# A change to a kernel

A Trainium2 kernel in raw Bass. Each change is traced through the code before it is run; then its result is given, and at the end why.

## The inputs

From the reference program:

~~~python
D_MODEL = 1024
BATCH = 1
SEQ = 128
DEPTH = 2
DEC_BATCH = 1
DEC_SEQ = 512
PAST_LEN = 128
GRID_W = 64
D_MIX = D_MODEL
D_ATTN = D_MIX // 2
D_CONV = D_MIX - D_ATTN
N_HEADS = 4
HEAD_DIM = D_ATTN // (2 * N_HEADS)
V_DIM = 2 * HEAD_DIM
CONV_W = 3
D_FF = 2816
ROPE_BASE = 10000.0
EPS = 1e-6
Q_BLOCK = 128
N_MOD = 6
D_IN = 3 * D_ATTN + 3 * D_CONV
SPLITS = (D_ATTN, 2 * D_ATTN, 3 * D_ATTN, 3 * D_ATTN + D_CONV, 3 * D_ATTN + 2 * D_CONV)
kernel_name = 'hybrid_diffattn_shortconv_dit_step'
_drawn_inputs = setup_inputs
def setup_inputs(seed: int = 0) -> dict:
    key = jax.random.key(seed)
    ks = jax.random.split(key, 24)
    f32 = jnp.float32
    nrm = lambda k, shape, s: jax.random.normal(k, shape, f32) * s
    return {
        'x_prompt': nrm(ks[0], (BATCH, SEQ, D_MODEL), 1.0),
        'x_sample': nrm(ks[1], (DEC_BATCH, DEC_SEQ, D_MODEL), 1.0),
        'cache_k': nrm(ks[2], (DEC_BATCH, DEPTH, PAST_LEN, N_HEADS, 2, HEAD_DIM), 1.0),
        'cache_v': nrm(ks[3], (DEC_BATCH, DEPTH, PAST_LEN, N_HEADS, V_DIM), 1.0),
        'c': nrm(ks[4], (DEC_BATCH, D_MODEL), 1.0),
        'c_ctx': nrm(ks[5], (D_MODEL,), 1.0),
        'w_mod': nrm(ks[6], (DEPTH, D_MODEL, N_MOD * D_MODEL), D_MODEL ** -0.5),
        'b_mod': nrm(ks[7], (DEPTH, N_MOD * D_MODEL), 0.02),
        'norm1_g': 1.0 + nrm(ks[8], (DEPTH, D_MODEL), 0.02),
        'w_in': nrm(ks[9], (DEPTH, D_MODEL, D_IN), D_MODEL ** -0.5),
        'q_norm_g': 1.0 + nrm(ks[10], (DEPTH, HEAD_DIM), 0.02),
        'k_norm_g': 1.0 + nrm(ks[11], (DEPTH, HEAD_DIM), 0.02),
        'lambda_q1': nrm(ks[12], (DEPTH, HEAD_DIM), 0.1),
        'lambda_k1': nrm(ks[13], (DEPTH, HEAD_DIM), 0.1),
        'lambda_q2': nrm(ks[14], (DEPTH, HEAD_DIM), 0.1),
        'lambda_k2': nrm(ks[15], (DEPTH, HEAD_DIM), 0.1),
        'subln_g': 1.0 + nrm(ks[16], (DEPTH, V_DIM), 0.02),
        'conv_w': nrm(ks[17], (DEPTH, CONV_W, D_CONV), CONV_W ** -0.5),
        'conv_norm_g': 1.0 + nrm(ks[18], (DEPTH, D_CONV), 0.02),
        'w_out': nrm(ks[19], (DEPTH, D_MIX, D_MODEL), D_MIX ** -0.5),
        'norm2_g': 1.0 + nrm(ks[20], (DEPTH, D_MODEL), 0.02),
        'w_up': nrm(ks[21], (DEPTH, D_MODEL, 2 * D_FF), D_MODEL ** -0.5),
        'ffn_conv_w': nrm(ks[22], (DEPTH, CONV_W, 2 * D_FF), CONV_W ** -0.5),
        'w_down': nrm(ks[23], (DEPTH, D_FF, D_MODEL), D_FF ** -0.5),
    }
def setup_inputs(seed=0):
    import zlib
    import numpy as np
    out = dict(_drawn_inputs(seed))
    spreads = {}
    factors = {'norm1_g': 2.932,
     'q_norm_g': 8.0,
     'lambda_q1': 3.171,
     'lambda_q2': 4.166,
     'lambda_k2': 5.615,
     'subln_g': 6.35,
     'conv_norm_g': 5.401,
     'norm2_g': 3.163}
    for name, (base, spread) in spreads.items():
        noise = np.random.default_rng([zlib.crc32(name.encode()), seed]).standard_normal(out[name].shape)
        drawn = base * np.exp(spread * noise) if base else spread * noise
        out[name] = __import__('jax').numpy.asarray(drawn.astype(out[name].dtype))
    for name, factor in factors.items():
        out[name] = (out[name] * factor).astype(out[name].dtype)
    return out
~~~

## The kernel

This version passes the check below. Parts that the changes do not touch are left out, as marked.

~~~python
import math
from contextlib import ExitStack
import concourse.bass as bass
import numpy as np
from concourse import mybir
F32 = mybir.dt.float32
F32R = mybir.dt.float32r
ALU = mybir.AluOpType
ACT = mybir.ActivationFunctionType
AX = mybir.AxisListType
ds = bass.ds
P = 128
D = 1024
KT = D // P
DEPTH = 2
# ... lines 16 to 27 left out
NT = len(TOK_TILES)
# ... lines 29 to 32 left out
B_RMS = [(5, 6), (5, 6), (3, 4)]
B_SUM, C_SUM = 6, 400
# ... lines 35 to 46 left out
CHUNKS = [6, 6, 5, 5]
# ... lines 48 to 62 left out
LAST = DEPTH - 1
POOL_FULL = 2
GAP_A = [10] * LAST + [6]
def load_order(l):
    order = []
    for n in range(2, N_SPLIT):
# ... lines 69 to 73 left out
        elif l < LAST and n >= O_U + 2:
            order.append(("pair", n - O_U + 4))
    if l < LAST:
# ... lines 77 to 79 left out
def pair_home(l, h):
    if h == GAP_A[l] + 1:
        return "x"
    return "t" if h >= 6 and h % 2 == 0 else "p"
def pair_landed(l, h):
    homes = [(i, j) for i in range(DEPTH) for j in range(2, GAP_A[i] + 2) if pair_home(i, j) == pair_home(l, h)]
# ... lines 86 to 97 left out
def down_banks(c, m):
    last = bank_set(s_gates(c)[-1])
    other = BANKS[1 - last][0:2]
    return [other, (2, 5), BANKS[last][0:2]][m % 3]
# ... lines 102 to 123 left out
HALVES = 24
N_SMALL = 8
N_ROWS = 10
# ... lines 127 to 133 stand in the diff
    return 2 if l is not None and h == GAP_A[l] + 1 else MOD_BANK
def sum_bank(l, h):
    return 4 if l and h == 1 else mod_bank(l, h)
LAM_INIT = [0.8 - 0.6 * math.exp(-0.3 * i) for i in range(DEPTH)]
def hybrid_step(nc, x_prompt, x_sample, cache_k, cache_v, c_sample, c_ctx, w_mod, b_mod, norm1_g, w_in, q_norm_g,
# ... lines 139 to 141 left out
    with ctx:
        def sb(name, shape, dt=F32, scope=None):
            return (scope or ctx).enter_context(nc.sbuf_tensor(name, shape, dt))
        def sem(name):
            return ctx.enter_context(nc.semaphore(name))
# ... lines 147 to 151 left out
        w_hi = sb("w_hi", [P, 2, SLOT], F32R)
        w_lo = sb("w_lo", [P, 2, SLOT], F32R)
        rms5 = sb("rms5", [P, NT])
# ... lines 155 to 161 stand in the diff
        junk = sb("junk", [P, VD])
        rope = sb("rope", [P, 2, 4, HD])
        vecs = sb("vecs", [P, DEPTH, V_N])
# ... lines 165 to 249 left out
        ps = ctx.enter_context(nc.psum_tensor("ps", [P, 8, 512], F32))
# ... lines 251 to 278 left out
                                                       sem("setup_read"))
        lam_ready, lam_exp, cT_ready = sem("lam_ready"), sem("lam_exp"), sem("cT_ready")
        xT_full, xT_read = sem("xT_full"), sem("xT_read")
# ... lines 282 to 288 stand in the diff
                             "qkT_full", "qkT_read", "v_ready"))
        nk_out = sem("nk_out")
        conv_full, cg_read, xb_read = sem("conv_full"), sem("cg_read"), sem("xb_read")
# ... lines 292 to 294 left out
        orms_ready, on_ready, oT_full, oT_hi, oT_read, mix_ready = (
            sem(s) for s in ("orms_ready", "on_ready", "oT_full", "oT_hi", "oT_read", "mix_ready"))
# ... lines 297 to 332 left out
        def _(sp):
            def load(b, src, t0, tiles, cols, width):
                hf = tiles // 2
                dst = raw[:, b, 0:tiles * width].rearrange("p (t n) -> p t n", n=width)
                for s in range(2):
                    sp.dma_start(dst[:, s * hf:(s + 1) * hf, :],
                                 src[:, ds(t0 + s * hf, hf), ds(cols, width)]).then_inc(raw_full[b], 16)
# ... lines 340 to 344 left out
            sp.dma_start(ident[:, :], ident_in).then_inc(id_in, 16)
# ... lines 346 to 369 left out
            for l in range(DEPTH):
# ... lines 371 to 487 left out
                def down_block(c, q):
                    last = s_gates(c)[-1]
                    if q == 0:
                        sp.wait_ge(up_lo[1], su(l, last) + 1)
                        for b in (2, 4):
                            sp.wait_ge(sum_full[b], summed(l, last))
                        sp.wait_ge(sum5_ready, su(l, last) + 1)
                    elif q == 1:
                        sp.wait_ge(up_lo[3], su(l, last) + 1)
# ... lines 497 to 506 left out
                if l < LAST:
# ... lines 508 to 519 left out
        def _(pool):
# ... lines 521 to 534 left out
            for l in range(DEPTH):
# ... lines 536 to 547 left out
                def add_block(dst, src, which):
                    pool.dma_start(raw_f[:, BLK * dst:BLK * (dst + 1)], raw_f[:, BLK * src:BLK * (src + 1)],
                                   accum_op=ALU.add).then_inc(sum_full[which], 16)
                def first_sum(g):
                    a22, b = a22_block(g), s1_block(g)
                    pool.wait_ge(blk_full[a22], loaded(l, g, a22))
# ... lines 554 to 560 stand in the diff
                    pool.wait_ge(xr_ready, KT * l + k + 1)
                    part = hfull[:, k, C_PROMPT:C_PROMPT + SEQ]
                    nc.gpsimd.tensor_scalar(part, part, gain[:, k, 0:1], modv[:, 3, k, 0:1], ALU.mult, ALU.add
                                            ).then_inc(hp_ready, 1)
                first_sum(FIRST)
                for g in S_GATES:
# ... lines 567 to 575 left out
                    nc.gpsimd.tensor_tensor(b5, b5, b2, ALU.add).then_inc(sum5_ready, 1)
# ... lines 577 to 589 left out
        def _(pe):
            mm = nc.tensor.matmul
            homes = {"p": (mod_p, modp_full), "t": (mod_t, modt_full), "x": (mod_x, modx_full)}
            def gemm(out, b, kt, width, col, mov_hi, mov_lo):
                wh = w_hi[:, b, 0:kt * width].rearrange("p (t n) -> p t n", n=width)
                wl = w_lo[:, b, 0:kt * width].rearrange("p (t n) -> p t n", n=width)
                for k in range(kt):
                    mm(out, wh[:, k, col:col + P], mov_hi(k), start=k == 0, stop=False)
                    mm(out, wh[:, k, col:col + P], mov_lo(k), start=False, stop=False)
                    ins = mm(out, wl[:, k, col:col + P], mov_hi(k), start=False, stop=k == kt - 1)
                return ins
            def mod_sum(l, h, u, b):
                if b in homes:
                    buf, full = homes[b]
                    pe.wait_ge(full, pair_landed(l, h))
                    wu = buf[:, u, :].rearrange("p (t n) -> p t n", n=UC)
                    if b != "x" and u == 0:
                        pe.wait_ge(mod_ready, MOD_LAYER_G * l + h + MOD_PRE_G)
                elif b == "q":
                    pe.wait_ge(modq_full[2 * h + u], 16 * (l + 1))
                    wu = mod_q[:, 2 * h + u, :].rearrange("p (t n) -> p t n", n=UC)
                    if u == 0 and not (l and h):
                        pe.wait_ge(mod_ready, MOD_LAYER_G * l + h + MOD_PRE_G)
                else:
                    if h and u == 0:
                        pe.wait_ge(mod_ready, h)
                    pe.wait_ge(pre_full[h + 4 * u], 32)
                    wu = pre_unit(h + 4 * u).rearrange("p (t n) -> p t n", n=UC)
                for part in range(2):
                    for q in range(4):
                        k = 4 * part + q
                        ins = mm(ps[QUAD * q:QUAD * (q + 1), sum_bank(l, h), u * UC:(u + 1) * UC], cT[:, k, :],
                                 wu[:, k, :], start=part == 0, stop=part == 1)
                ins.then_inc(mod_used, 1)
            def mod_turn(l, h):
                if l is None:
                    pe.wait_ge(row_read, h + 1)
                else:
                    pe.wait_ge(row_read, MOD_LAYER_G * l + h + (MOD_PRE_G + 1))
                if l and h == 1:
                    pe.wait_ge(mod_ready, MOD_LAYER_G * l + MOD_PRE_G + 1)
                for t in range(4):
                    ins = nc.tensor.transpose(ps[:, mod_bank(l, h), t * P:(t + 1) * P],
                                              mod_row[:, t * P:(t + 1) * P], ident[:, :])
                ins.then_inc(modT_full, 1)
# ... lines 635 to 640 stand in the diff
                        pe.wait_ge(sq_ready, 16 * l + KT * (1 + which // 2))
                    for t in range(NT):
                        c0 = C_SUM + NT * last + t
                        ins = mm(ps[:, B_SUM, c0:c0 + 1], part[:, TOK_TILES[t]:TOK_TILES[t] + P], ones[:, 0:1],
                                 start=True, stop=True)
                ins.then_inc(stat_full, 1)
            def spread(l, which, t0=0, t1=NT):
# ... lines 648 to 657 stand in the diff
            pe.sem_inc(unit_done[1], 1)
            pe.sem_inc(stat_full, 1)
            def turn_out(j):
# ... lines 661 to 665 left out
                for s in range(4):
                    ins = nc.tensor.transpose(ps[:, YT_BANKS[j], s * P:(s + 1) * P],
                                              x[:, 4 * kh + s, TOK_TILES[t]:TOK_TILES[t] + P], ident[:, :])
                ins.then_inc(yT_full, 1)
            def pre_sum(h):
                for u in range(2):
                    mod_sum(None, h, u, None)
            def x_sample(ks):
                for k in ks:
# ... lines 675 to 677 left out
                    for t in range(4):
                        ins = nc.tensor.transpose(ps[:, bank, t * P:(t + 1) * P], xin[:, 1 + t, k * P:(k + 1) * P],
                                                  ident[:, :])
                    ins.then_inc(xT_full, 1)
            def idle_products(n):
                for _ in range(n):
                    mm(ps[:, 6, 0:P], ones[:, :], ones[:, :], start=True, stop=True)
# ... lines 685 to 688 left out
            for j in range(2):
                for t in range(4):
                    ins = nc.tensor.transpose(ps[:, j, t * P:(t + 1) * P],
                                              xin[:, 0, (4 * j + t) * P:(4 * j + t + 1) * P], ident[:, :])
# ... lines 693 to 697 left out
            nc.tensor.transpose(ps[:, 7, 0:P], crow[:, :], ident[:, :]).then_inc(setup_full, 1)
# ... lines 699 to 704 left out
            for l in range(DEPTH):
                for r in range(3):
                    ins = nc.tensor.transpose(ps[:, 5 + l, r * P:(r + 1) * P], vrow[:, l, r, :], ident[:, :])
                ins.then_inc(setup_full, 1)
            pe.wait_ge(xT_read, 2 + 5)
            mm(ps[:, 1, 0:256], ones[0:1, :], brow[0:1, 512:768], start=True, stop=True)
            mm(ps[:, 0, :], ones[0:1, :], brow[0:1, 0:512], start=True, stop=True).then_inc(setup_full, 1)
# ... lines 712 to 718 left out
            for l in range(DEPTH):
# ... lines 720 to 840 left out
                def qk_scores(i):
# ... lines 842 to 846 left out
                    if t == 0:
                        for s in range(2):
                            ins = mm(scores[:, s * N_KEY:s * N_KEY + SEQ],
# ... lines 850 to 855 left out
                    for j, parts in enumerate((((512, N_KEY), (384, N_KEY)), ((0, 512), (0, 384)))):
                        for n, (ql, kl) in enumerate(((0, 0), (0, 1), (1, 0))):
                            for s, (a, e) in enumerate(parts):
                                if s and j and n == 0:
                                    pe.wait_ge(bank3_first, (ROUNDS - NH) * l + (hd * (NT - 1) + t))
                                ins = mm(scores[:, s * N_KEY + a:s * N_KEY + e],
# ... lines 862 to 868 left out
                def transposes(i):
# ... lines 870 to 872 left out
                    for j in range(len(key_tiles(i))):
                        ins = nc.tensor.transpose(probsT[:, j * P:(j + 1) * P], probs[:, i % 2, 0, j * P:(j + 1) * P],
                                                  ident[:, :])
                    ins.then_inc(aT_full, 1)
                def pv(i):
# ... lines 878 to 883 left out
                    for j, kt in enumerate(tiles):
                        ins = mm(ps[:, 7, 0:VD], aT[:, j * P:(j + 1) * P], v[:, kt, hd * VD:(hd + 1) * VD],
# ... lines 886 to 889 left out
                for i in range(HALVES):
                    conv_half(i)
                    if i == 0:
                        mod_turn(l, 5)
# ... lines 894 to 896 left out
                    if 2 <= i < ROUNDS + 2:
                        pv(i - 2)
                    if 1 <= i < ROUNDS + 1:
# ... lines 900 to 911 stand in the diff
                                  for half in (w_hi, w_lo))
                        out = ps[:, 2 * j + h, 0:HALF]
                        for k in range(k0, k1):
                            if n == 0 and j == 0 and k >= 4:
                                pe.wait_ge(mix_ready, MIXN * l + (4 * h + k - 3))
                            hh, hl = (part[:, k, h * HALF:(h + 1) * HALF] for part in (h_hi, h_lo))
                            mm(out, wh[:, k, :], hh, start=k == 0, stop=False)
                            mm(out, wh[:, k, :], hl, start=False, stop=False)
                            ins = mm(out, wl[:, k, :], hh, start=False, stop=k == KT - 1)
                        if k1 == KT and h:
                            ins.then_inc(unit_done[b] if j else out_full, 1)
                    if n == 0:
# ... lines 924 to 931 stand in the diff
                        for h in range(2):
                            chain(0, h, 4)
                            chain(1, h, 4)
                    else:
                        for j in range(2):
                            pe.wait_ge(x_ready, 16 * l + (2 * n + j + 7))
                            chain(j, 0)
                            if l < LAST:
                                if n == 1 and j == 0:
                                    pair_sum(6)
                                elif n > 1 and j == 0:
# ... lines 943 to 948 stand in the diff
                                    mod_turn(l, 6)
                                elif n == 1:
                                    pair_sum(7)
                pe.wait_ge(o_read, ROUNDS * l + ROUNDS)
# ... lines 953 to 962 stand in the diff
                    mod_sum(l, GAP_A[l] + 1, u, "x")
                def gate_tile(g, k):
                    wh, wl = (half[:, g, :].rearrange("p (s t n) -> p s t n", s=2, n=P) for half in (w_hi, w_lo))
                    for s in range(2):
                        for h in range(2):
                            out = ps[:, B_GATE[g][s][h], 0:HALF]
                            hh, hl = (half[:, k % KH, (B21 if k >= KH else B11) + h, :] for half in (hc_hi, hc_lo))
                            mm(out, wh[:, s, k, :], hh, start=k == 0, stop=False)
                            mm(out, wh[:, s, k, :], hl, start=False, stop=False)
                            ins = mm(out, wl[:, s, k, :], hh, start=False, stop=k == KT - 1)
                    return ins
                pe.wait_ge(split_full[0], usable(l, G_U))
                for k in range(KT):
                    pe.wait_ge(h2_ready, KT * l + k + 1)
                    ins = gate_tile(0, k)
                    if k == 1:
                        mod_turn(l, GAP_A[l])
                    elif k == 4:
                        mod_turn(l, GAP_A[l] + 1)
                ins.then_inc(unit_done[0], 1)
                pe.wait_ge(split_full[1], usable(l, G_U + 1))
                pe.wait_ge(mod_ready, MOD_LAYER_G * l + (MOD_PRE_G + GAP_A[l] + 2))
# ... lines 985 to 987 left out
                def product(b, part, bank, first):
                    out = ps[:, bank, 0:HALF]
                    hh, hl, slot = (hc_hi, hc_lo, part) if part < T1 else (ht_hi, ht_lo, part - T1)
                    for k in range(KH):
                        c0 = BLK * b + P * k
                        mm(out, whi_f[:, c0:c0 + P], hh[:, k, slot, :], start=first and k == 0, stop=False,
                           skip_group_check=not first)
                        mm(out, whi_f[:, c0:c0 + P], hl[:, k, slot, :], start=False, stop=False,
                           skip_group_check=not first)
                        ins = mm(out, wlo_f[:, c0:c0 + P], hh[:, k, slot, :], start=False, stop=k == KH - 1,
# ... lines 998 to 1083 left out
        def _(act):
# ... lines 1085 to 1123 left out
            def rms_of(l, which, scale):
                act.wait_ge(sum_ready, 3 * l + (1 + which))
                A(rms5[:, :], rms5[:, :], ACT.Sqrt, bias=eps[:, :], scale=scale).then_inc(rms_ready, 1)
# ... lines 1127 to 1146 left out
            for l in range(DEPTH):
# ... lines 1148 to 1191 left out
                def item(p, t):
# ... lines 1193 to 1197 left out
                    A(sq[:, 0:D_ATTN], ps[:, t, :], ACT.Square).then_inc(qsq_ready, 1)
# ... lines 1199 to 1209 left out
                for p in range(3):
# ... lines 1211 to 1217 left out
                    for t in range(2 if p == 0 else 0, NT):
# ... lines 1219 to 1226 left out
                        if p < 2:
                            item(p, t)
                            continue
# ... lines 1230 to 1241 left out
                for i in range(HALVES):
# ... lines 1243 to 1276 left out
                    if 2 <= i < ROUNDS + 2:
                        if r == ROUNDS - 1:
                            act.drain()
                            A(ssq_o[:, :], ssq_o[:, :], ACT.Sqrt, bias=eps[:, :], scale=1.0 / VD
                              ).then_inc(orms_ready, 1)
                for t in range(NT):
                    c0 = TOK_TILES[t]
# ... lines 1284 to 1290 stand in the diff
                    for k in range(4):
                        act.wait_ge(tmp_ready, NORMED * l + (NORM1 + 4 * h + k + 1))
                        for c0, n, hf, p0, s in PIECES:
                            if hf == h:
                                ins = A(h_hi[:, 4 + k, c0:c0 + n], tmp_h[:, k, p0:p0 + n], ACT.Copy)
                        ins.then_inc(hh_ready, 1)
                def square(k, i=None):
                    act.wait_ge(x_ready, at(16 * l + (KT + k + 1), i, 2))
                    kx = at(k % KT * T, i, 2 * T)
                    A(sq[:, :], xf[:, ds(kx, T)] if i is not None else xf[:, kx:kx + T], ACT.Square
                      ).then_inc(sq_ready, 1)
                for n in range(4):
                    square(2 * n)
                    if l < LAST:
# ... lines 1305 to 1323 left out
                for k in range(KT):
                    h_full(k)
                    h_high(k)
                    if k == 4:
                        act.wait_ge(modT_full, MOD_LAYER_G * l + (MOD_PRE_G + GAP_A[l] + 1))
                        rows(l, GAP_A[l] + 1)
# ... lines 1330 to 1420 left out
                for c in range(len(CHUNKS)):
# ... lines 1422 to 1451 left out
                    last = CH0[c] + CHUNKS[c] - 1
# ... lines 1453 to 1484 left out
        def _(dve):
            V = nc.vector
            def first_post(h):
                dve.wait_ge(modT_full, h + 1)
                turned = ps[:, MOD_BANK, :].rearrange("p (v t q m) -> p v t m q", v=2, q=4, m=QUAD)
                for vec in range(2):
                    V.tensor_reduce(modv[:, vec, 2 * h:2 * h + 2, :], turned[:, vec, :, 0:2, :], axis=AX.X, op=ALU.add)
                dve.drain()
                bias = vecs[:, 0, V_BMOD:V_BMOD + 2 * KT].rearrange("p (v k) -> p v k", v=2)
                V.tensor_tensor(modv[:, 0:2, 2 * h:2 * h + 2, :], modv[:, 0:2, 2 * h:2 * h + 2, :],
                                bias[:, :, 2 * h:2 * h + 2].unsqueeze(3).broadcast_to([P, 2, 2, 2]), ALU.add
                                ).then_inc(mod_ready, 1)
            def mod_post(l, h):
                dve.wait_ge(modT_full, MOD_LAYER_G * l + (MOD_PRE_G + h + 1))
                vec = (h // 2 + 2) % NMOD
                c0 = vec * KT + 4 * (h % 2)
                if h < 8:
                    bias = vecs[:, l, V_BMOD + c0:V_BMOD + c0 + 4]
                else:
                    bias = vecs[:, l + 1, V_BMOD + c0:V_BMOD + c0 + 4]
                half = modv[:, vec, 4 * (h % 2):4 * (h % 2) + 4, :]
                V.tensor_reduce(half, ps[:, mod_bank(l, h), :].rearrange("p (t q m) -> p t m q", q=4, m=QUAD)[
                    :, :, 0:2, :], axis=AX.X, op=ALU.add)
                dve.drain()
                V.tensor_tensor(half, half, bias.unsqueeze(2).broadcast_to([P, 4, 2]), ALU.add
                                ).then_inc(mod_ready, 1)
            V.memset(crow[:, :], 0.0)
            V.memset(ones[:, :], 1.0)
            dve.drain()
# ... lines 1514 to 1518 left out
            dve.drain()
# ... lines 1520 to 1530 left out
            for k in range(KT):
                dve.wait_ge(xT_full, k + 3)
                V.tensor_copy(x[:, k, C_SAMPLE:C_SAMPLE + DEC], ps[:, (2 + k) % 5, :]).then_inc(xT_read, 1)
                if k == 2:
# ... lines 1535 to 1537 left out
                    dve.drain()
                    dve.sem_inc(cT_ready, 1)
                elif k == KT - 2:
                    dve.wait_ge(halves_ready, 1)
                    V.tensor_tensor(rms5[:, :], rms5[:, :], rms5b[:, :], ALU.add).then_inc(sum_ready, 1)
            dve.wait_ge(setup_full, 2)
            V.tensor_copy(vecs[:, 0, :], ps[:, 5, 0:V_N])
# ... lines 1545 to 1558 stand in the diff
                dve.wait_ge(hi_done[b], at(l * SPLIT_SLOT + (n // 2 + 1), i))
                V.tensor_tensor(w_lo[:, b, 0:size], raw[:, b, 0:size], w_hi[:, b, 0:size].bitcast(F32),
                                ALU.subtract).then_inc(split_full[b], 1)
            dve.wait_ge(rows_copied, 1)
            for l in range(DEPTH):
                V.tensor_scalar(vecs[:, l, V_SUB:V_SUB + 1], vecs[:, l, V_SUB:V_SUB + 1], 1.0 - LAM_INIT[l], None,
                                ALU.mult)
            lv = lamb[:, :, :, :].rearrange("p (a c) l n -> p a c (l n)", c=2)
            V.tensor_tensor(lamp[:, :, :, :].rearrange("p a l n -> p a (l n)"), lv[:, :, 0, :], lv[:, :, 1, :],
                            ALU.mult)
            dve.drain()
            V.tensor_reduce(lam_s[:, :], lamp[:, :, :, :].rearrange("p a l n -> p (a l) n"), axis=AX.X, op=ALU.add
# ... lines 1571 to 1577 left out
            for l in range(DEPTH):
                def split_lo(n, i=None, size=SLOT):
                    split_lo_of(l, n, i, size)
                def gains(vec, gain_col, k0=0, k1=KT):
                    V.scalar_tensor_tensor(out=gain[:, k0:k1, :], in0=modv[:, vec + 1, k0:k1, :], scalar=1.0,
                                           in1=vecs[:, l, gain_col + k0:gain_col + k1].unsqueeze(2).broadcast_to(
                                               [P, k1 - k0, 2]), op0=ALU.add, op1=ALU.mult)
                def reciprocals(which):
                    reciprocals_of(l, which)
# ... lines 1587 to 1591 left out
                def norm_pair(k0):
                    def scaled(i, pieces):
                        for c0, n, h, p0, s in pieces:
                            ins = V.scalar_tensor_tensor(
                                out=hn[:, i % 4, c0:c0 + n], in0=x[:, i, c0:c0 + n], scalar=gain[:, i, s:s + 1],
                                in1=ps[:, B_RMS[0][h], p0:p0 + n], op0=ALU.mult, op1=ALU.mult)
                        ins.then_inc(tmp_ready, 1)
                    def low(k, s):
                        c0, n = ((C_PROMPT, SEQ), (C_SAMPLE, DEC))[s]
                        dve.wait_ge(hh_ready, 2 * k + s + 1)
                        V.scalar_tensor_tensor(
                            out=h_lo[:, k, c0:c0 + n], in0=hn[:, k % 4, c0:c0 + n], scalar=modv[:, 0, k, s:s + 1],
                            in1=h_hi[:, k, c0:c0 + n].bitcast(F32), op0=ALU.add, op1=ALU.subtract
                            ).then_inc(h_ready, 1)
                    if k0 == 0:
                        dve.wait_ge(rb_full, NT)
# ... lines 1608 to 1617 left out
                    dve.drain()
                def norm_tiles(k0, k1):
                    dve.wait_ge(rb_full, 3 * NT * l + NT)
                    for i in range(k0, k1 + 1):
# ... lines 1622 to 1630 left out
                        if i >= k0 + 1:
                            k = i - 1
                            for s, (c0, n) in enumerate(((C_PROMPT, SEQ), (C_SAMPLE, DEC))):
                                dve.wait_ge(hh_ready, NORMED * l + 2 * k + s + 1)
                                V.scalar_tensor_tensor(
                                    out=h_lo[:, k, c0:c0 + n], in0=hn[:, k % 4, c0:c0 + n],
                                    scalar=modv[:, 0, k, s:s + 1], in1=h_hi[:, k, c0:c0 + n].bitcast(F32),
                                    op0=ALU.add, op1=ALU.subtract).then_inc(h_ready, 1)
                    dve.drain()
# ... lines 1640 to 1652 left out
                def clear_pads():
# ... lines 1654 to 1656 left out
                    dve.drain()
                if l:
                    clear_pads()
                    gains(0, V_N1)
                    dve.drain()
# ... lines 1662 to 1667 left out
                else:
                    for k in range(0, KT, 2):
                        if k:
                            first_post(k // 2)
                        dve.drain()
                        gains(0, V_N1, k, k + 2)
                        dve.drain()
# ... lines 1675 to 1682 left out
                    dve.drain()
# ... lines 1684 to 1694 left out
                for p in range(3):
# ... lines 1696 to 1698 left out
                    for t in range(NT if p < 2 else 0):
# ... lines 1700 to 1712 left out
                        dve.drain()
                        V.tensor_tensor(groups(q), groups(q),
                                        st8[:, n % 2, :].unsqueeze(2).broadcast_to([P, 8, HD]), ALU.mult)
                        dve.drain()
# ... lines 1717 to 1731 left out
                        dve.drain()
                        V.tensor_tensor(qn[:, t, :], rt[:, 0, :], rt[:, 1, :], ALU.add).then_inc(qk_ready, 1)
# ... lines 1734 to 1741 left out
                for i in range(HALVES):
                    unit, tile, h = i // 4, (i % 4) // 2, i % 2
                    pair, kind = divmod(unit, 3)
                    if 1 <= i < ROUNDS + 1:
# ... lines 1746 to 1748 left out
                        V.reciprocal(rec[:, r, :], sums[:, r, :])
                        dve.drain()
                        V.tensor_tensor(rec[:, r, 1:2], rec[:, r, 1:2], neglam[:, l:l + 1], ALU.mult)
                        V.tensor_scalar(probs[:, r, 0, 0:w], probs[:, r, 0, 0:w], rec[:, r, 0:1], None, ALU.mult)
                        dve.drain()
                        V.scalar_tensor_tensor(out=probs[:, r, 0, 0:w], in0=probs[:, r, 1, 0:w],
                                               scalar=rec[:, r, 1:2], in1=probs[:, r, 0, 0:w], op0=ALU.mult,
                                               op1=ALU.add).then_inc(a_ready, 1)
                    if i == ROUNDS + 2:
                        dve.wait_ge(orms_ready, l + 1)
                        V.reciprocal(ssq_o[:, :], ssq_o[:, :])
                        dve.drain()
                        V.tensor_tensor(o[:, :, :], o[:, :, :],
                                        ssq_o[:, :].unsqueeze(2).broadcast_to([P, ROUNDS, VD]),
                                        ALU.mult).then_inc(on_ready, 1)
# ... lines 1764 to 1770 left out
                    if kind == 1:
                        dve.wait_ge(cg_read, 8 * l + (4 * pair + i % 4 + 1))
                        V.tensor_tensor(z[:, cols], ps[:, h, 0:HALF], z[:, cols], ALU.mult).then_inc(xb_read, 1)
                    elif kind == 2:
                        k = 2 * pair + tile
                        V.tensor_tensor(y[:, k, cols], ps[:, h, 0:HALF], tap[:, tile, cols], ALU.mult
                                        ).then_inc(xb_read, 1)
                    if i < ROUNDS:
                        w = P if i % NT == 0 else N_KEY
                        dve.wait_ge(qk_full, ROUNDS * l + (i + 1))
                        V.reduce_max(mx[:, i % 2, :],
                                     scores[:, 0:2 * N_KEY].rearrange("p (s n) -> p s n", s=2)[:, :, 0:w], AX.X)
                        dve.drain()
                        V.tensor_scalar(nbias[:, i % 2, :], mx[:, i % 2, :], -SCALE, None, ALU.mult
# ... lines 1785 to 1789 left out
                    if kind == 1 and h:
# ... lines 1791 to 1793 left out
                        dve.drain()
                        V.tensor_scalar(tap[:, tile, :], z, cw(1), None, ALU.mult)
                        for j, off in ((0, 0), (2, 2)):
                            dve.drain()
                            V.scalar_tensor_tensor(out=tap[:, tile, 1:T - 1], in0=z[:, off:off + T - 2],
                                                   scalar=cw(j), in1=tap[:, tile, 1:T - 1], op0=ALU.mult, op1=ALU.add)
                        dve.drain()
                    elif kind == 2 and h:
                        dve.drain()
# ... lines 1803 to 1815 stand in the diff
                    V.scalar_tensor_tensor(out=h_lo[:, 0:4, c0:c0 + P],
                                           in0=ps[:, OT_BANKS[t], :].rearrange("p (s n) -> p s n", n=P),
# ... lines 1818 to 1824 stand in the diff
                    dve.wait_ge(rb_full, 3 * NT * l + (NT + (NT if h else 3)))
                    segs = [(c0, n, p0) for c0, n, hf, p0, s in PIECES if hf == h]
                    for i in range(4 + LAG):
                        if i < 4:
                            for c0, n, p0 in segs:
                                ins = V.scalar_tensor_tensor(out=tmp_h[:, i, p0:p0 + n], in0=y[:, i, c0:c0 + n],
                                                             scalar=vecs[:, l, V_CNG + i:V_CNG + i + 1],
                                                             in1=ps[:, B_RMS[1][h], p0:p0 + n],
                                                             op0=ALU.mult, op1=ALU.mult)
                            ins.then_inc(tmp_ready, 1)
                        if i >= LAG:
                            k = i - LAG
                            dve.wait_ge(hh_ready, NORMED * l + (NORM1 + 4 * h + k + 1))
                            for c0, n, p0 in segs:
                                ins = V.tensor_tensor(h_lo[:, 4 + k, c0:c0 + n], tmp_h[:, k, p0:p0 + n],
                                                      h_hi[:, 4 + k, c0:c0 + n].bitcast(F32), ALU.subtract)
                            ins.then_inc(mix_ready, 1)
                    dve.drain()
                def add_to_x(banks, vec, k, i, signal):
                    for c0, n, h, p0, s in PIECES:
# ... lines 1845 to 1848 left out
                        ins = V.scalar_tensor_tensor(out=xs, in0=ps[:, banks[h], p0:p0 + n], scalar=gate, in1=xs,
                                                     op0=ALU.mult, op1=ALU.add)
                    ins.then_inc(signal, 1)
                def add_square(k, i, last):
                    dve.wait_ge(sq_ready, at(16 * l + (KT + k + 1), i, 2))
                    ins = V.tensor_tensor(ssq[:, :], ssq[:, :], sq[:, :], ALU.add)
                    if last:
                        ins.then_inc(ssq_ready, 1)
                    else:
                        dve.drain()
                V.memset(ssq[:, :], 0.0)
                for k in range(KT):
                    n = O_U + k // 2
                    if k % 2:
                        dve.wait_ge(unit_done[n % 2], done(l, n))
                    else:
                        dve.wait_ge(out_full, 4 * l + (k // 2 + 1))
# ... lines 1866 to 1877 stand in the diff
                gains(3, V_N2)
                reciprocals(2)
                dve.wait_ge(rb_full, 3 * NT * l + 3 * NT)
                b0, b1 = B_RMS[2]
                for i in range(KT + 2):
                    if i < KT:
                        V.tensor_tensor(hfv[:, i, :, :], x[:, i, :].rearrange("p (h n) -> p h n", h=2),
                                        ps[:, b0:b1 + 1, 0:HALF], ALU.mult).then_inc(xr_ready, 1)
                    if i == 2:
                        dve.wait_ge(mod_used, MOD_LAYER * l + (MOD_PRE + 2 * GAP_A[l] + 2))
                        V.tensor_copy(mod_row[:, :], ps[:, mod_bank(l, GAP_A[l]), :]).then_inc(row_read, 1)
                    if i == 5:
                        mod_post(l, GAP_A[l])
# ... lines 1891 to 1897 left out
                mod_post(l, GAP_A[l] + 1)
# ... lines 1899 to 1903 left out
                def taps(g, s, j):
                    w = V_FFN + j * V_FT + s * (V_FT // 2) + g
                    u = ub_held if g == HELD else ub
                    return V.scalar_tensor_tensor(out=cen[:, s, 1:T - 1], in0=u[:, s, j:j + T - 2],
                                                  scalar=vecs[:, l, w:w + 1], in1=cen[:, s, 1:T - 1], op0=ALU.mult,
                                                  op1=ALU.add)
# ... lines 1910 to 1917 left out
                def gate_mult(g):
# ... lines 1919 to 1921 left out
                    V.tensor_tensor(gt[:, :], cen[:, 0, :], cen[:, 1, :], ALU.mult).then_inc(gm_ready, 1)
# ... lines 1923 to 1966 left out
                dve.drain()
# ... lines 1968 to 1979 left out
                for c in range(len(CHUNKS)):
# ... lines 1981 to 2014 left out
                    last = CH0[c] + CHUNKS[c] - 1
# ... lines 2016 to 2063 left out
    both = np.stack([np.cos(ang), np.sin(ang) * sign]).astype(np.float32)
# ... lines 2065 to 2087 left out
~~~

## The check

Each version is built for the chip and then run in the instruction-level simulator with its race detector on. The run must end, and the outputs must be finite and agree with the reference within bounds. A version can fail by a data race, a semaphore race, a deadlock, NaN or inf, wrong values, a read of memory that it has not written, or a refusal by the build. The simulator fills memory that was never written with NaN and refuses most reads of bytes that still belong to an earlier tile.

## Change 1, to the kernel above

~~~diff
--- before.py
+++ after.py
@@ -127,7 +127,7 @@
 YT_BANKS = [6, 7, 0, 1, 3, 4, 2, 5, 6, 7]
 YT_EARLY = 3
 YT_WAITS = {0: 4, 2: 6, 4: 7, NT: KT}
-OT_BANKS = [2, 3, 4, 0, 1]
+OT_BANKS = [2, 3, 4, 7, 5]
 MOD_BANK = 7
 PRE_SLOT = {0: 0, 4: 2, 1: 1, 5: 3, 2: 4, 6: 5, 3: 6, 7: 7}
 def mod_bank(l, h):
@@ -155,7 +155,6 @@
         rms5b = sb("rms5b", [P, NT])
         ssq = sb("ssq", [P, T])
         sq = sb("sq", [P, T])
-        diag = sq
         tmp = sb("tmp", [P, 2, T])
         ident = sb("ident", [P, P])
         ones = sb("ones", [P, P])
@@ -282,7 +281,7 @@
         x_ready, sq_ready, ssq_ready = sem("x_ready"), sem("sq_ready"), sem("ssq_ready")
         stat_full, rms_ready = sem("stat_full"), sem("rms_ready")
         sum_ready = sem("sum_ready")
-        diag_ready, rb_full = sem("diag_ready"), sem("rb_full")
+        recip_ready, rb_full = sem("recip_ready"), sem("rb_full")
         tmp_ready, hh_ready, h_ready = sem("tmp_ready"), sem("hh_ready"), sem("h_ready")
         qkv_full, qkv_read, qsq_ready, qsum_ready, qrms_ready, qk_ready, qkT_full, qkT_read, v_ready = (
             sem(s) for s in ("qkv_full", "qkv_read", "qsq_ready", "qsum_ready", "qrms_ready", "qk_ready",
@@ -554,7 +553,7 @@
                     pool.wait_ge(blk_full[b], loaded(l, g, b))
                     add_block(b, a22, 1)
                 pool.wait_ge(hi_done[1], l * SPLIT_SLOT + (G_U + 1) // 2 + 1)
-                pool.wait_ge(diag_ready, 3 * NT * (l + 1))
+                pool.wait_ge(recip_ready, 3 * (l + 1))
                 nc.gpsimd.tensor_tensor(w_lo[:, 1, :], raw[:, 1, :], w_hi[:, 1, :].bitcast(F32), ALU.subtract
                                         ).then_inc(split_full[1], 1)
                 for k in range(POOL_FULL, KT):
@@ -635,6 +634,8 @@
             def stat(l, which, between=None):
                 pe.wait_ge(ssq_ready, 3 * l + (1 + which))
                 for last, part in enumerate((ssq, sq)):
+                    if last and which == 1:
+                        break
                     if last and between:
                         between()
                     if last and which != 1:
@@ -648,10 +649,10 @@
                 for t, off, n, h, p0 in TILE_CUTS:
                     if not t0 <= t < t1:
                         continue
-                    if off == 0:
-                        pe.wait_ge(diag_ready, 3 * NT * l + (NT * which + t + 1))
-                    ins = mm(ps[:, B_RMS[which][h], p0:p0 + n], ones[:, :], diag[:, t * P + off:t * P + off + n],
-                             start=True, stop=True)
+                    if t == t0 and off == 0:
+                        pe.wait_ge(recip_ready, 3 * l + (which + 1))
+                    ins = mm(ps[:, B_RMS[which][h], p0:p0 + n], rms5[:, t:t + 1].broadcast_to([P, P]),
+                             ident[:, off:off + n], start=True, stop=True)
                     if off + n == P:
                         ins.then_inc(rb_full, 1)
             pe.sem_inc(unit_done[0], 1)
@@ -900,12 +901,11 @@
                         transposes(i - 1)
                 pe.wait_ge(on_ready, l + 1)
                 for t in range(NT):
-                    if t == 3:
-                        stat(l, 1)
                     for hd in range(NH):
                         ins = nc.tensor.transpose(ps[:, OT_BANKS[t], hd * P:(hd + 1) * P], o[:, hd * NT + t, :],
                                                   ident[:, :])
                     ins.then_inc(oT_full, 1)
+                stat(l, 1)
                 def out_unit(n, b):
                     def chain(j, h, k0=0, k1=KT):
                         wh, wl = (half[:, b, :].rearrange("p (t n) -> p t n", n=UC)[:, :, j * P:(j + 1) * P]
@@ -924,8 +924,8 @@
                         pe.wait_ge(x_ready, 16 * l + 8)
                         pe.wait_ge(oT_read, NT * l + 3)
                         chain(1, 0, 0, 4)
+                        pe.wait_ge(oT_read, NT * l + NT)
                         spread(l, 1)
-                        pe.wait_ge(oT_read, NT * l + NT)
                         chain(1, 1, 0, 4)
                         chain(0, 0, 0, 4)
                         chain(0, 1, 0, 4)
@@ -943,6 +943,11 @@
                                     mod_turn(l, n + 5)
                                 elif n > 1:
                                     pair_sum(n + 6)
+                            if l < LAST and n == 3 and j == 1:
+                                chain(1, 1, 0, 4)
+                                mod_turn(l, 9)
+                                chain(1, 1, 4)
+                                continue
                             chain(j, 1)
                             if l < LAST:
                                 if n == 1 and j == 0:
@@ -953,10 +958,8 @@
                 for n in range(4):
                     pe.wait_ge(split_full[n % 2], usable(l, O_U + n))
                     out_unit(n, n % 2)
-                if l < LAST:
-                    mod_turn(l, 9)
+                mod_sum(l, GAP_A[l], 0, "t")
                 stat(l, 2)
-                mod_sum(l, GAP_A[l], 0, "t")
                 spread(l, 2)
                 mod_sum(l, GAP_A[l], 1, "t")
                 for u in range(2):
@@ -1284,7 +1287,7 @@
                     act.wait_ge(oT_full, NT * l + (t + 1))
                     A(h_hi[:, 0:4, c0:c0 + P], ps[:, OT_BANKS[t], :].rearrange("p (s n) -> p s n", n=P), ACT.Copy,
                       scale=vecs[:, l, V_SUB:V_SUB + 1]).then_inc(oT_hi, 1)
-                    if t == 2:
+                    if t == NT - 1:
                         rms(1, 1.0 / D_CONV)
                 split_hi(C_U + 7)
                 for h in range(2):
@@ -1545,14 +1548,14 @@
             def reciprocals_of(l, which):
                 if l or which:
                     dve.wait_ge(stat_full, 3 * l + (1 + which))
-                    V.tensor_reduce(rms5[:, :], ps[:, B_SUM, C_SUM:C_SUM + 2 * NT].rearrange(
-                        "p (a t) -> p t a", a=2), axis=AX.X, op=ALU.add).then_inc(sum_ready, 1)
+                    if which == 1:
+                        V.tensor_copy(rms5[:, :], ps[:, B_SUM, C_SUM:C_SUM + NT]).then_inc(sum_ready, 1)
+                    else:
+                        V.tensor_reduce(rms5[:, :], ps[:, B_SUM, C_SUM:C_SUM + 2 * NT].rearrange(
+                            "p (a t) -> p t a", a=2), axis=AX.X, op=ALU.add).then_inc(sum_ready, 1)
                 dve.wait_ge(rms_ready, 3 * l + (1 + which))
-                V.reciprocal(rms5[:, :], rms5[:, :])
+                V.reciprocal(rms5[:, :], rms5[:, :]).then_inc(recip_ready, 1)
                 dve.drain()
-                for t in range(NT):
-                    V.tensor_scalar(diag[:, t * P:(t + 1) * P], ident[:, :], rms5[:, t:t + 1], None, ALU.mult
-                                    ).then_inc(diag_ready, 1)
             reciprocals_of(0, 0)
             def split_lo_of(l, n, i=None, size=SLOT):
                 b = n % 2
@@ -1803,13 +1806,12 @@
                         if k == 0:
                             V.tensor_tensor(ssq[:, :], y[:, k, :], y[:, k, :], ALU.mult)
                         else:
-                            ins = V.tensor_tensor(sq[:, :], y[:, k, :], y[:, k, :], ALU.mult)
+                            V.tensor_tensor(sq[:, :], y[:, k, :], y[:, k, :], ALU.mult)
+                            dve.drain()
+                            ins = V.tensor_tensor(ssq[:, :], ssq[:, :], sq[:, :], ALU.add)
                             if k == 3:
                                 ins.then_inc(ssq_ready, 1)
                             dve.drain()
-                            if k < 3:
-                                V.tensor_tensor(ssq[:, :], ssq[:, :], sq[:, :], ALU.add)
-                                dve.drain()
                 for t in range(NT):
                     c0 = TOK_TILES[t]
                     dve.wait_ge(oT_hi, NT * l + (t + 1))
@@ -1818,7 +1820,7 @@
                                            scalar=vecs[:, l, V_SUB:V_SUB + 1],
                                            in1=h_hi[:, 0:4, c0:c0 + P].bitcast(F32),
                                            op0=ALU.mult, op1=ALU.subtract).then_inc(oT_read, 1)
-                    if t == 2:
+                    if t == NT - 1:
                         reciprocals(1)
                 split_lo(C_U + 7)
                 for h in range(2):
@@ -1866,12 +1868,12 @@
                     add_to_x((2 * (k % 2), 2 * (k % 2) + 1), 2, k, None, x_ready)
                     if k < KT - 1:
                         add_square(k, None, k == KT - 2)
+                    if k == KT - 2 and l < LAST:
+                        mod_post(l, 9)
                     if k % 2 and k < KT - 1:
                         if l < LAST:
                             mod_post(l, 6 + k // 2)
                         split_lo(n + 2)
-                if l < LAST:
-                    mod_post(l, 9)
                 dve.drain()
                 V.memset(ps[:, B_RMS[2][0], 0:130:129], 0.0)
                 V.memset(ps[:, B_RMS[2][1], 320:322], 0.0)
~~~

### Trace

1. The hunks, in order.
- `OT_BANKS` becomes [2,3,4,7,5], so o tiles 3 and 4 move from banks 0,1 to 7,5.
- `diag` (an alias of `sq`) is removed, and `diag_ready` becomes `recip_ready`.
- Pool's wait becomes `recip_ready >= 3*(l+1)`.
- `stat(l,1)` sums `ssq` only.
- `spread` uses `rms5[:, t:t+1].broadcast_to([P, P])` as stationary and `ident` as moving.
- `stat(l,1)` moves after all five transposes, and the `oT_read` NT wait moves ahead of `spread(l,1)`.
- `mod_turn(l,9)` moves inside the last chain of out unit 3, and `mod_sum(l,GAP_A[l],0,"t")` moves ahead of `stat(l,2)`.
- On ACT, `rms(1)` moves to t == 4.
- `reciprocals_of` copies for which == 1 and increments once on the reciprocal.
- On DVE, the conv squares all accumulate into `ssq`, `reciprocals(1)` moves to t == 4, and `mod_post(l,9)` moves to k == 6.

2. Bank 7 for t = 3. Could a PV result still be unread there? `pe.wait_ge(o_read, ROUNDS * l + ROUNDS)` comes only later. The transposes wait `on_ready`. DVE signals it after `dve.wait_ge(orms_ready, l + 1)`, which ACT signals after `act.drain()` at r == ROUNDS-1, and the multiply that carries `on_ready` consumes all of `o`. A complete `o` and a complete `ssq_o` imply that bank 7 was read. Bank 7 is next written by `pair_sum(6)` in n = 1 (or by `mod_sum` in LAST), after PE has passed `oT_read, NT*l+NT`; DVE's read follows ACT's through `oT_hi`. Both directions are ordered.

3. Bank 5 for t = 4. `B_RMS[1]` is (5,6), so an early spread would overwrite tile 4. The moved `pe.wait_ge(oT_read, NT * l + NT)` now stands before `spread(l, 1)`, so tile 4 has been read by then. The bank `probsT` occupies is not printed; its transposes feed `aT`, which PV needs, so whatever it read is finished by `on_ready`. In bank 6, columns 400 to 404 are read by DVE's copy before `sum_ready`, then `rms_ready`, then `recip_ready`, for which spread waits.

4. Banks 0 and 1. The old transposes are gone; does `chain(0,0,0,4)` follow the last conv read of those banks? It follows `oT_read` NT, incremented on DVE after the conv loop, whose last trip (i = 23, kind 2, h = 1) begins its square with `dve.drain()`. Ordered.

5. Conv sum of squares. k = 0 writes `ssq`. k = 1, 2, 3 write `sq`, drain, add into `ssq`, then drain. At k = 3 the add carries `ssq_ready`. So `ssq` holds four squares, and `C_SUM + t` alone is the whole sum; the copy of NT columns is [P,5] to [P,5]. In `stat`, the break leaves `ins` at the fifth matmul, so `stat_full` rises once. `V.memset(ssq)` comes after `reciprocals(1)` has waited on `stat_full`, so PE has finished reading. ACT's `square(0)` writes `sq` only after `x_ready` 16l+9, issued by DVE after its last drain. No overlap.

6. Spread algebra. out[m,j] = sum over k of rms5[k,t] * ident[k,off+j] = rms5[off+j,t], equal to ones.T @ diag. Both operands are fp32 in SBUF. The stationary has partitions on dim 0 and a free step of 0; the Trainium skill describes an operand as start plus step/count pairs, which a zero step fits, and [P,1] already has the size-1 dim to broadcast. Legal on the printed facts.

7. New hazard: PE now reads `rms5`, which DVE and ACT rewrite in place. The next DVE write, for which = 1, waits `stat_full` 3l+2. That `stat` sits after `spread(l,0)` on PE, and the Trainium skill's TensorE page states that matmuls start and complete in program order. The same holds for spread(l,1) before stat(l,2), and spread(l,2) before the next layer's stat. ACT's Sqrt waits `sum_ready`, later still. Closed.

8. Counts. `recip_ready` rises 3 per layer: (0,0) gives 1, (0,1) 2, (0,2) 3, (1,0) 4. Spread waits 3l+which+1, taken when t == t0 and off == 0, which covers partial calls. Pool waits for 3 and then 6, after `stat(l,2)`; PE has then finished out unit 3 and its reads of `w_lo[1]`, so Pool's overwrite is safe.

9. Cycle around the normalisation. PE issues five transposes, then stat waits `ssq_ready` from i = 23. ACT and DVE clear five tiles needing only `oT_full` and `oT_hi`. DVE then waits `stat_full`, copies, and signals `sum_ready`; ACT at t == 4 does the root; DVE does the reciprocal. PE's spread needs only that. PE's `split_full` wait for O_U could block if O_U were split after the oT loop; DVE's `split_lo(C_U + 7)` is there, but it is an odd-buffer unit if C_U is even, and passing code had it in the same place relative to the out units. The definition of C_U is left out; the call itself is unchanged, and nothing moved ahead of it waits on out products.

10. `mod_turn(l,9)` in the last chain. n = 3, j = 1: chain(1,0), `pair_sum(9)`, then k 0..3 into bank 3, four transposes into bank 7, then k 4..7 with start False and stop at 7. `unit_done` rises only in the second part, as `k1 == KT`. The `continue` skips a tail that acts only for n == 1.

11. Does this wait on itself? `mod_turn` needs `row_read` for pair 9. ACT's loop does `square(2 * n)` and then an `if l < LAST:` block. At n = 3, square(6) needs x_ready from add_to_x(6), which needs `out_full` from j = 0, already given. Were the row copy after square(7), it would need `unit_done` from the second half and lock. The block's body is left out, but it begins directly after square(6), so nothing printed puts it later.

12. DVE `mod_post(l,9)` at k = 6 follows posts 6, 7 and 8 at k = 1, 3, 5; `modT_full` needs PE and ACT only, not k = 7. `pair_sum(9)` needs post 8, done at k = 5. The post writes modv vec (4+2)%6 = 0, while add_to_x uses vec 2. No cycle and no clash.

13. `mod_sum(l,10,0,"t")` before stat: it needs post 9 (k = 6) and the pair-10 load. In LAST it needs post 5 and pair 6. Bank 7 has been read by then. The load's issuer waits are partly left out; nothing printed ties them to `stat(l,2)`. DVE's memsets touch banks 3 and 4 after k = 7, while PE is in banks 6 and 7.

14. Forecast: no fault survives on the printed lines. The riskiest new access is PE reading `rms5` directly, closed by `dve.wait_ge(stat_full, 3 * l + (1 + which))` ahead of each rewrite. The residual risk is a deadlock at `mod_turn(l, 9)` or at the earlier `mod_sum`, in lines left out. The version is expected to pass.

Verdict before the run: it passes the check (chance of passing: 82 in 100).

### Result

The version passed the check.

## Why change 1 passed

A near version failed with a data race:

~~~text
PsumBankConflict: PSUM bank conflict (core 0): PE WRITE(ps) and the earlier DVE READ(ps) both use PSUM bank 0, partitions 0-31, and nothing orders them: the earlier instruction is DVE instruction #351 and engine PE is only synchronized with DVE instructions through #350.
Prior Instruction I-16086 : DVE TensorTensor wait:S[conv_full]>=18 out=[dt.float32@y_set+1932:[[2576, 128], [1, 322]]] in=[dt.float32@ps_set:[[4096, 128], [1, 322]], dt.float32@tmp_set+644:[[1288, 128], [1, 322]]] op=AluOpType.mult  update:S[xb_read]++1
[cut]
~~~

From that version to this one:

~~~diff
--- before.py
+++ after.py
@@ -128,5 +128,5 @@
 YT_EARLY = 3
 YT_WAITS = {0: 4, 2: 6, 4: 7, NT: KT}
-OT_BANKS = [2, 3, 4, 0, 1]
+OT_BANKS = [2, 3, 4, 7, 5]
 MOD_BANK = 7
 PRE_SLOT = {0: 0, 4: 2, 1: 1, 5: 3, 2: 4, 6: 5, 3: 6, 7: 7}
@@ -925,6 +925,6 @@
                         pe.wait_ge(oT_read, NT * l + 3)
                         chain(1, 0, 0, 4)
+                        pe.wait_ge(oT_read, NT * l + NT)
                         spread(l, 1)
-                        pe.wait_ge(oT_read, NT * l + NT)
                         chain(1, 1, 0, 4)
                         chain(0, 0, 0, 4)
~~~

The place most likely to break was o tiles 3 and 4. The last wait PE passes before the five transposes is `pe.wait_ge(on_ready, l + 1)`, and DVE signals `on_ready` at i == ROUNDS + 2 = 22 (ROUNDS is NH × NT = 20), ahead of that trip's `V.tensor_tensor(y[:, k, cols], ps[:, h, 0:HALF], ...)`.

The message names that product: output `y_set+1932`, which is 3 × 644, so k = 3, h = 0, bank 0. PE is synchronized only through #350; the read is #351. The PE write is likely tile 3's transpose. Bank 1, read at i = 23, was equally unprotected (not run).

In the kernel before the change, `if t == 3: stat(l, 1)` protected both banks: it waited for `ssq_ready`, which DVE raises after those reads. The change moves `stat(l, 1)` behind the transposes. `OT_BANKS = [2, 3, 4, 7, 5]` keeps them off banks 0 and 1; the first product there follows `oT_read`.

Bank 5 is also in `B_RMS[1]`, so tile 4's reads must be complete before `spread(l, 1)` writes there: `pe.wait_ge(oT_read, NT * l + NT)` stands before it, and the wait for `recip_ready` in `spread`, raised on DVE after its read of tile 4, covers them too.

The deciding rule, that two engines may not touch one bank and quadrant unordered, is the Trainium skill's PSUM page's and the message's.

On a chip. No chip run of this version is shown, and a pass in the simulator leaves that open.

The trace in hindsight. Steps 2 to 4 decided it: banks 7 and 5 are free once `on_ready` is raised, the moved `oT_read` wait guards bank 5, and banks 0 and 1 are next written after the conv reads. 

Step 4 says "The old transposes are gone" without saying that the departed `stat(l, 1)` wait had guarded them; the last step ranks the `rms5` reads as riskiest, while the near version broke at bank 0.

Steps 3 (the bank of `probsT`), 9 (`C_U`), 11 (the row copy in ACT's block) and 13 (the load's issuer) rested partly on left-out lines. The pass settles their deadlock and race doubts for the simulator.

To carry over. When a call containing a semaphore wait is moved later on PE, list the PSUM banks written by the instructions it used to precede, and check that another wait orders each bank's last reader or that those writes now go to other banks.
